# A change to a kernel

A Trainium2 kernel in raw Bass. Each change is traced through the code before it is run; then its result is given, and at the end why.

## The inputs

From the reference program:

~~~python
D_MODEL = 1024
BATCH = 1
SEQ = 512
DEPTH = 2
N_A = max(1, DEPTH // 2)
N_B = DEPTH - N_A
HGRN_HEADS = 8
HGRN_DK = D_MODEL // HGRN_HEADS
HGRN_DV = D_MODEL // HGRN_HEADS
HGRN_FDIM = HGRN_HEADS * HGRN_DK
HGRN_CHUNK = 16
SB_HEADS = 8
SB_HEAD_DIM = 128
SB_DIM = SB_HEADS * SB_HEAD_DIM
SB_QBLOCK = 128
PEER_HEADS = 4
PEER_NKEYS = 128
PEER_N = PEER_NKEYS * PEER_NKEYS
PEER_DK = 256
PEER_TOPK = 16
PEER_TOKEN_BLOCK = 128
NORM_EPS = 1e-6
DEPTH_2 = 1
H_A = 4
DK_A = 128
DV_A = 128
W_A = H_A * DV_A
CONV_W = 4
CHUNK = 64
H_B = 4
R_KV = 128
DV_B = 128
W_B = H_B * DV_B
H_IDX = 8
D_IDX = 64
TOPK_MAX = 256
Q_BLOCK = 128
N_BUCKETS = 32
MAX_EXACT = 16
MAX_DIST = 128
EPS = 1e-6
SPLITS = (3 * W_A, W_A, H_A, H_A, H_B * R_KV, R_KV, W_B, H_IDX * D_IDX, D_IDX, H_IDX)
SPLIT_OFFSETS = (3072 // 2, 2048, 2052, 2056, 2568, 2696, 3208, 3720, 3784)
D_IN = 3792
_drawn_inputs = setup_inputs
def setup_inputs(seed=0):
    out = dict(first_inputs(seed))
    for name, value in second_inputs(seed + 1).items():
        if name != "x":
            out[name + "_2"] = value
    return out
def setup_inputs(seed=0):
    import zlib
    import numpy as np
    out = dict(_drawn_inputs(seed))
    spreads = {}
    factors = {'norm_mix_g': 5.547,
     'norm_ffn_g': 11.333,
     'hgrn_lb_logits': 3.596,
     'hgrn_onorm_g': 7.281,
     'kv_ada_b': 5.399,
     'kv_norm_g': 7.911,
     'final_norm_g': 2.695,
     'b_ada_2': 4.402,
     'g_gdn_2': 27.914,
     'g_kv_2': 8.0,
     'rel_bias_2': 2.828,
     'g_post_2': 10.834}
    for name, (base, spread) in spreads.items():
        noise = np.random.default_rng([zlib.crc32(name.encode()), seed]).standard_normal(out[name].shape)
        drawn = base * np.exp(spread * noise) if base else spread * noise
        out[name] = __import__('jax').numpy.asarray(drawn.astype(out[name].dtype))
    for name, factor in factors.items():
        out[name] = (out[name] * factor).astype(out[name].dtype)
    return out
~~~

## The kernel

This version passes the check below. Parts that the changes do not touch are left out, as marked.

~~~python
from contextlib import ExitStack
import concourse.bass as bass
from concourse import mybir
P = 128
T = 512
NT = T // P
D = 1024
ND = D // P
H = 8
CH = 16
NCH = P // CH
EPS = 1e-6
PH = 4
TOPK = 16
NKEYS = 128
NEXP = NKEYS * NKEYS
SLOTS = PH * TOPK
HA = 4
HB = 4
HI = 8
NSEL = 128
NB = 32
ZR = T + P
LEVELS = 7
NEG = -1.0e30
LOW = -3.0e38
WCOLS = 512
NRING = 3
VCOLS = 256
# ... lines 30 to 36 stand in the diff
ALU = mybir.AluOpType
ACT = mybir.ActivationFunctionType
AX = mybir.AxisListType
VEC = {}
_at = 0
for _name, _n in (("c", 8), ("c_2", 8), ("bias", 136), ("mix_g", 16), ("ffn_g", 16), ("kv_g", 8), ("lb", 16),
                  ("onorm_g", 8), ("pre_g", 8), ("conv", 48), ("gdn_g", 1), ("post_g", 8)):
    VEC[_name] = (_at, _n)
    _at += _n
NVEC = _at
MOD0, MOD1, MODK, MOD2, NMOD = 0, 48, 96, 112, 136
C_ID, C_ONE, C_GE, C_LE, C_LEV = 0, 1, 2, 3, 4
NCONST = C_LEV + LEVELS
class Chain:
    def __init__(self, eng, sem):
        self.eng, self.sem, self.n = eng, sem, 0
    def __call__(self, ins, but=0):
        self.n += 1
        ins.then_inc(self.sem, 1)
        if self.n > but:
            self.eng.wait_ge(self.sem, self.n - but)
def slab_plan():
    def cut(name, layer, n):
        return [(name, layer, [(WCOLS * i, WCOLS)]) for i in range(n)]
    plan = {"hgrn_in": cut("hgrn_w_in", 0, 8),
            "hgrn_out": cut("hgrn_w_out", 0, 2), "peer_q0": cut("peer_w_q", 0, 2), "kv": cut("kv_w", None, 4),
            "sb_q": cut("sb_w_q", 0, 2), "sb_out": cut("sb_w_out", 0, 2), "peer_q1": cut("peer_w_q", 1, 2),
            "in2": [("w_in_2", 0, [(2048, 8), (2568, 128), (3720, 72)])]
                   + [("w_in_2", 0, [(a, WCOLS)]) for a in (3208, 0, 512, 1024, 1536, 2056, 2696)],
            "out2": cut("w_out_2", 0, 2)}
    return plan
def vector_plan():
    wide = [("ada_w", 0, 6), ("ada_w", 1, 6), ("kv_ada_w", None, 2), ("w_ada_2", 0, 3)]
    return [(name, layer, c) for name, layer, n in wide for c in range(0, n * D, VCOLS)]
def program(nc, io, out):
    with ExitStack() as ctx:
        build(nc, io, out, ctx)
def build(nc, io, out, ctx):
    uses = {}
    def sbuf(stack, name, shape, dt=F32):
        uses[name] = uses.get(name, 0) + 1
        if uses[name] > 1:
            name = f"{name}_{uses[name]}"
        return stack.enter_context(nc.sbuf_tensor(name, shape, dt))
    spent = []
    def sems(stack, *names):
        some = [nc.alloc_semaphore(name=n) for n in names]
        stack.callback(spent.extend, some)
        return some
# ... lines 86 to 89 left out
    ps = ctx.enter_context(nc.psum_tensor("ps", [P, 8, 512], F32))
# ... lines 91 to 97 left out
    rows = sbuf(ctx, "rows", [P, 5, D])
    ring = sbuf(ctx, "ring", [P, NRING, ND, WCOLS])
    ident, ones = const[:, C_ID, :], const[:, C_ONE, :]
# ... lines 101 to 110 left out
    w_loaded = sems(ctx, *[f"w_loaded{i}" for i in range(NRING)])
# ... lines 112 to 114 left out
    def load_slab(eng, i):
# ... lines 116 to 120 left out
        to = 0
        for a, n in parts:
            eng.dma_start(ring[:, i % NRING, :, to:to + n], src[:, :, a:a + n]).then_inc(w_loaded[i % NRING], 16)
            to += n
# ... lines 125 to 127 left out
    v_loaded = sems(ctx, *[f"v_loaded{i}" for i in range(NVRING)])
# ... lines 129 to 135 left out
    def project(name, slab_jobs, vectors=(), after=None, beside=None):
# ... lines 137 to 142 left out
        with ExitStack() as st:
            filled, vector_done, part_sum, act_out, dve_out, dve_step, act_step = sems(
# ... lines 145 to 147 left out
            with nc.Block(no_gpsimd_drain=True) as block:
# ... lines 149 to 203 left out
                def _(dve):
                    step = Chain(dve, dve_step)
                    def vector_parts(a, b):
                        for m in range(a, b):
# ... lines 208 to 212 left out
                            acc = psums[:, m % NPART, :]
                            for k in range(ND):
                                one, part = cond[:, k:k + 1], vring[:, i % NVRING, k, :]
                                if k == 0:
                                    ins = nc.vector.tensor_scalar(acc, part, one, None, ALU.mult)
                                else:
                                    dve.wait_ge(part_sum, ND * m + k)
                                    ins = nc.vector.scalar_tensor_tensor(acc, part, one, acc, ALU.mult, ALU.add)
# ... lines 221 to 249 left out
    def copy_out(dst):
        def evac(eng, bank, step):
            src = bank[:, :dst.free_size()] if len(dst.shape) == 2 else bank.rearrange("p (a b) -> p a b", b=dst.shape[2])
            if eng is nc.scalar:
                return eng.activation(dst, src, ACT.Copy)
            return eng.tensor_copy(dst, src)
        return evac
    def func_out(dst, func, scale=1.0):
        def evac(eng, bank, step):
            return eng.activation(dst, bank[:, :dst.free_size()], func, scale=scale)
        return evac
    def norm_to_xT(name, mods, work=None):
        with ExitStack() as st:
# ... lines 263 to 266 left out
            squared, scaled, turned, act_out, dve_out, step_s, root_in, root_mid, root_out = sems(
                st, *[name + x for x in ("_squared", "_scaled", "_turned", "_act_out", "_dve_out", "_step",
                                         "_root_in", "_root_mid", "_root_out")])
            with nc.Block(no_gpsimd_drain=True) as block:
                @block.scalar
                def _(act):
# ... lines 273 to 278 left out
                    for k in range(0, ND, 2):
                        act.wait_ge(turned, k + 1)
                        for i, (to, _, _, shift) in enumerate(mods):
                            nc.scalar.activation(to[:, k, :], ps[:, k, :], ACT.Identity, bias=shift[:, k:k + 1],
                                                 scale=norm_a[:, i, k:k + 1]).then_inc(act_out, 1)
                @block.vector
                def _(dve):
# ... lines 286 to 291 left out
                    for i, (_, gain, scale, _) in enumerate(mods):
                        step(nc.vector.tensor_scalar(norm_a[:, i], scale, 1.0, None, ALU.add))
# ... lines 294 to 297 left out
                    for k in range(1, ND, 2):
                        dve.wait_ge(turned, k + 1)
                        for i, (to, _, _, shift) in enumerate(mods):
                            nc.vector.tensor_scalar(to[:, k, :], ps[:, k, :], norm_a[:, i, k:k + 1], shift[:, k:k + 1],
                                                    ALU.mult, ALU.add).then_inc(dve_out, 1)
                @block.tensor
                def _(pe):
                    for k in range(ND):
                        for t in range(NT):
                            if k == 0:
                                pe.wait_ge(scaled, t + 1)
                            mm = nc.tensor.transpose(ps[:, k, P * t:P * t + P], xn[:, t, P * k:P * k + P], ident)
                        mm.then_inc(turned, 1)
    def add_gated(row):
        def make(t, c0, tmp):
            def evac(eng, bank, step):
                step(eng.tensor_tensor(tmp[:, :], bank[:, :WCOLS], rows[:, row, c0:c0 + WCOLS], ALU.mult))
# ... lines 315 to 317 left out
    def project_back(name, key, row):
        with ExitStack() as st:
            tmp = sbuf(st, name + "_tmp", [P, WCOLS])
            make = add_gated(row)
# ... lines 322 to 324 left out
    def root(act, n, x, root_in, root_mid, root_out):
# ... lines 326 to 328 left out
        nc.scalar.activation(x, x, ACT.Exp, scale=-0.5).then_inc(root_out, 1)
    def turn_to_xT(name, src, gain):
        with ExitStack() as st:
            turned, act_out = sems(st, name + "_turned", name + "_act_out")
            with nc.Block(no_gpsimd_drain=True) as block:
                @block.tensor
                def _(pe):
                    for k in range(ND):
                        for t in range(NT):
                            mm = nc.tensor.transpose(ps[:, k, P * t:P * t + P], src[:, t, P * k:P * k + P], ident)
                        mm.then_inc(turned, 1)
                @block.scalar
                def _(act):
                    for k in range(0, ND, 2):
                        act.wait_ge(turned, k + 1)
                        nc.scalar.activation(xT[:, k, :], ps[:, k, :], ACT.Copy, scale=gain[:, k:k + 1])
# ... lines 345 to 349 left out
    def make_rows():
        with ExitStack() as st:
            gp = sbuf(st, "gp", [P, ND])
            spread = sbuf(st, "spread", [P, 2, ND, P])
            diag_ready, summed, row_out, gp_ready = sems(st, "diag_ready", "summed", "row_out", "gp_ready")
            cols = [mod[:, MOD0 + 16:MOD0 + 24], mod[:, MOD0 + 40:MOD0 + 48],
                    mod[:, MOD1 + 16:MOD1 + 24], mod[:, MOD1 + 40:MOD1 + 48], gp[:]]
            with nc.Block(no_gpsimd_drain=True) as block:
                @block.vector
                def _(dve):
                    nc.vector.tensor_tensor(gp[:], mod[:, MOD2 + 16:MOD2 + 24], v("post_g"), ALU.mult).then_inc(gp_ready, 1)
                    dve.wait_ge(gp_ready, 1)
                    for i, col in enumerate(cols):
                        if i >= 2:
                            dve.wait_ge(summed, i - 1)
                        nc.vector.tensor_tensor(spread[:, i % 2], ident.unsqueeze(1).broadcast_to([P, ND, P]),
                                                col.unsqueeze(2).broadcast_to([P, ND, P]), ALU.mult).then_inc(diag_ready, 1)
                @block.tensor
                def _(pe):
                    for i in range(len(cols)):
                        pe.wait_ge(diag_ready, i + 1)
# ... lines 371 to 377 left out
                def _(act):
                    for i in range(len(cols)):
                        act.wait_ge(summed, i + 1)
                        nc.scalar.activation(rows[:, i, :], ps[:, 2 * (i % 2):2 * (i % 2) + 2, :].rearrange("p a b -> p (a b)"),
                                             ACT.Copy).then_inc(row_out, 1)
    def hgrn(q_all, f_all, v_all, g_all):
        def tile3(n, name):
            if n < 4:
                return xT[:, 2 * n:2 * n + 2, :].rearrange("p a b -> p (a b)").rearrange("p (h x) -> p h x", h=H)
            if n < 9:
                return rows[:, n - 4, :].rearrange("p (h x) -> p h x", h=H)
            return sbuf(stk, name, [P, H, P])[:]
        stk = ExitStack()
        with stk:
# ... lines 392 to 405 left out
            (gates_ready, log_ready, cum_ready, dif_ready, exp_ready, reach_ready, qg_ready, scored, masked, turned,
             kend_out, o_done, o_out, st_done, state_ready, gated, dve_s, root_in, root_mid, root_out) = sems(stk, *["hg_s_" + x for x in (
# ... lines 408 to 414 left out
            with nc.Block(no_gpsimd_drain=True) as block:
                @block.scalar
                def _(act):
                    act.wait_ge(gates_ready, 1)
                    for t, k in schedule:
# ... lines 420 to 424 left out
                        elif k == EXPS:
                            act.wait_ge(cum_ready, t + 1)
                            nc.scalar.activation(qd[p], cum, ACT.Exp).then_inc(exp_ready, 1)
                            nc.scalar.activation(kd[p], cum, ACT.Exp, scale=-1.0).then_inc(exp_ready, 1)
                            act.wait_ge(dif_ready, t + 1)
                            nc.scalar.activation(ke[p], ke[p], ACT.Exp).then_inc(exp_ready, 1)
                        elif k == TURN and t < NT - 1:
# ... lines 432 to 434 left out
                            nc.scalar.activation(kend, bank2(2), ACT.Copy).then_inc(kend_out, 1)
                        elif k == OUT:
                            act.wait_ge(o_done, t + 1)
                            nc.scalar.activation(o[t], bank2(4), ACT.Copy).then_inc(o_out, 1)
# ... lines 439 to 442 left out
                def _(pe):
                    for t, k in schedule:
# ... lines 445 to 456 left out
                        elif k == TURN and t < NT - 1:
# ... lines 458 to 460 left out
                            for a in range(H):
                                mm = nc.tensor.transpose(ps[:, 2 + a // 4, P * (a % 4):P * (a % 4) + P],
                                                         reach[NCH % NR][:, a, :], ident)
# ... lines 464 to 484 left out
                def _(dve):
                    step = Chain(dve, dve_s)
# ... lines 487 to 496 left out
                    for t, k in schedule:
# ... lines 498 to 517 left out
                        elif REACH <= k <= REACH + NCH:
# ... lines 519 to 522 left out
                            if c == NCH and t == NT - 1:
                                continue
# ... lines 525 to 551 left out
                            dve.wait_ge(st_done, t + 1)
                            if t:
                                dve.wait_ge(o_done, t + 1)
                                step(vec_e.tensor_tensor(state, state, pd[:, :, NCH:NCH + 1].broadcast_to([P, H, P]), ALU.mult))
                                vec_e.tensor_tensor(state, state, bank2(6), ALU.add).then_inc(state_ready, 1)
                            else:
                                vec_e.tensor_copy(state, bank2(6)).then_inc(state_ready, 1)
                        elif k == SUM:
                            dve.wait_ge(o_out, 2 * t + 2)
                            step(vec_e.tensor_reduce(ss[:], sq[t], AX.X, ALU.add))
                            vec_e.tensor_scalar(ss[:], ss[:], 1.0 / P, EPS, ALU.mult, ALU.add).then_inc(root_in, 1)
                        elif k == GATE:
                            dve.wait_ge(root_out, t + 1)
                            step(vec_e.tensor_tensor(o[t], o[t], ss[:].unsqueeze(2).broadcast_to([P, H, P]), ALU.mult))
                            if t < NT - 1:
                                dve.wait_ge(st_done, t + 1)
                            vec_e.tensor_tensor(head(v_all[:, t, :]), o[t], head(g_all[:, t, :]), ALU.mult).then_inc(gated, 1)
                            dve.wait_ge(gated, t + 1)
    def peer(l, row):
        with ExitStack() as st:
            xk = sbuf(st, "xk", [P, NT, D])
            norm_to_xT(f"p{l}", [(xT, v("ffn_g", 8 * l, 8), mod[:, 48 * l + 32:48 * l + 40], mod[:, 48 * l + 24:48 * l + 32])], work=xk)
            qr = sbuf(st, "qr", [P, 2 * PH, T])
            f = first_of[f"peer_q{l}"]
            keys = sbuf(st, "keys", [P, 2 * PH, NKEYS])
            sc = rows[:, 0, :].rearrange("p (g n) -> p g n", g=2 * PH)
            hot = sbuf(st, "hot", [P, SLOTS, TOPK])
            cand = hot[:].rearrange("p (h k) i -> p h (k i)", h=PH)
            iota16 = sbuf(st, "iota16", [P, TOPK])
            top = sbuf(st, "top", [P, 2 * PH, TOPK])
            topi = sbuf(st, "topi", [P, 2 * PH, TOPK], U32)
            topf = sbuf(st, "topf", [P, 2 * PH, TOPK])
            best = sbuf(st, "best", [P, PH, TOPK])
            flat = sbuf(st, "flat", [P, PH, TOPK], U32)
            part_i = sbuf(st, "part_i", [P, SLOTS], U32)
            part_f = sbuf(st, "part_f", [P, SLOTS])
            e1 = sbuf(st, "e1", [P, SLOTS])
            e2 = sbuf(st, "e2", [P, SLOTS])
            psum4 = sbuf(st, "psum4", [P, PH])
            idx = sbuf(st, "idx", [P, 2, SLOTS], U32)
            gate = sbuf(st, "gate", [P, 2, SLOTS])
            hid = sbuf(st, "hid", [P, 2, SLOTS])
            gelu_of = sbuf(st, "gelu", [P, NDIAG])
# ... lines 595 to 619 stand in the diff
                return a + 1 if t == 0 else PH + t
            def route(t, step):
                ve = nc.vector
                pieces = []
                def take():
                    if t == 0:
                        step.eng.wait_ge(iota_ready, 1)
                    step.eng.wait_ge(scored, t + 1)
                    ve.tensor_copy(sc.rearrange("p g n -> p (g n)"),
                                   ps[:, 0:2, :].rearrange("p a b -> p (a b)")).then_inc(taken, 1)
                    step.eng.wait_ge(taken, t + 1)
                pieces.append(take)
                def top16(some):
                    last = len(some) - 1
                    for i, (vals, best_v, best_i) in enumerate(some):
                        step(ve.max(best_v[:, 0:8], vals), but=last)
                    for i, (vals, best_v, best_i) in enumerate(some):
                        step(ve.max_index(best_i[:, 0:8], best_v[:, 0:8], vals), but=last)
                    for i, (vals, best_v, best_i) in enumerate(some):
                        step(ve.match_replace(vals, best_v[:, 0:8], vals, LOW), but=last)
                    for i, (vals, best_v, best_i) in enumerate(some):
                        step(ve.max(best_v[:, 8:16], vals), but=last)
                    for i, (vals, best_v, best_i) in enumerate(some):
                        step(ve.max_index(best_i[:, 8:16], best_v[:, 8:16], vals), but=last - i)
                square = [P, TOPK, TOPK]
                def halves(a):
                    top16([(sc[:, g, :], top[:, g, :], topi[:, g, :]) for g in (2 * a, 2 * a + 1)])
                def pairs(a):
                    step(ve.tensor_copy(topf[:, 2 * a:2 * a + 2, :], topi[:, 2 * a:2 * a + 2, :]), but=1)
                    step(ve.tensor_tensor(cand[:, a, :].rearrange("p (i j) -> p i j", j=TOPK),
                                          top[:, 2 * a, :].unsqueeze(2).broadcast_to(square),
                                          top[:, 2 * a + 1, :].unsqueeze(1).broadcast_to(square), ALU.add))
                    top16([(cand[:, a, :], best[:, a, :], flat[:, a, :])])
                def name(a):
                    own = slice(TOPK * a, TOPK * a + TOPK)
                    for s, dst in ((0, e1), (1, e2)):
                        if s == 0:
                            step(ve.tensor_scalar(part_i[:, own], flat[:, a, :], 4, None, ALU.logical_shift_right))
                        else:
                            step(ve.tensor_scalar(part_i[:, own], flat[:, a, :], TOPK - 1, None, ALU.bitwise_and))
                        step(ve.tensor_copy(part_f[:, own], part_i[:, own]))
                        step(ve.tensor_tensor(hot[:, own, :], part_f[:, own].unsqueeze(2).broadcast_to(square),
                                              iota16[:].unsqueeze(1).broadcast_to(square), ALU.is_equal))
# ... lines 663 to 673 left out
                def softmax(a, b):
                    step.eng.wait_ge(exps, shared_by(t, a))
                    step(ve.tensor_reduce(psum4[:, a:b], heads_of(a, b), AX.X, ALU.add))
                    step(ve.reciprocal(psum4[:, a:b], psum4[:, a:b]))
                    ve.tensor_tensor(heads_of(a, b), heads_of(a, b), psum4[:, a:b].unsqueeze(2).broadcast_to([P, b - a, TOPK]),
                                     ALU.mult).then_inc(shared, 1)
                if t == 0:
                    for a in range(PH):
                        pieces += [lambda a=a: halves(a), lambda a=a: pairs(a), lambda a=a: name(a), lambda a=a: shift(a, a + 1),
                                   lambda a=a: softmax(a, a + 1)]
                else:
                    for a in range(PH):
                        pieces += [lambda a=a: halves(a), lambda a=a: pairs(a), lambda a=a: name(a)]
                    pieces += [lambda: shift(0, PH), lambda: softmax(0, PH)]
                return pieces
            FIRST = 6
            LATER = 1 + 3 * PH + 2
            piece_slots = {0: [k for k in range(1, SLOTS, 2)], 1: [4 * i + 1 for i in range(LATER)]}
            def exps_after(t):
                slots = {}
                if t == 0:
                    for a in range(1, PH):
                        slots[piece_slots[0][5 * (a - 1) + 3]] = (0, a)
                    at = piece_slots[0][5 * (PH - 1) + LATER - 2]
# ... lines 698 to 702 left out
            with nc.Block() as block:
                @block.sync
                def _(sp):
                    sp.dma_start(keys[:], io["keysT"][l].rearrange("g k n -> k g n")).then_inc(keys_loaded, 16)
                    for g in range(2):
                        sp.wait_ge(made, made_at[4 + PH * (g + 1) - 1] + 1)
                        load_slab(sp, f + g + NRING)
                    sp.wait_ge(keys_loaded, 16)
                @block.tensor
                def _(pe):
                    def scores(t):
                        if t:
                            pe.wait_ge(taken, t)
                        for g in range(2 * PH):
                            mm = nc.tensor.matmul(ps[:, g // 4, P * (g % 4):P * (g % 4) + P],
                                                  qr[:, g, P * t:P * t + P], keys[:, g, :], start=True, stop=True)
                        mm.then_inc(scored, 1)
                    def make(m, j):
                        if j >= 2:
                            pe.wait_ge(made_out, j - 1)
                        bank = 6 + j % 2
                        if m < 2:
                            pe.wait_ge(w_loaded[(f + m) % NRING], w_parts[f + m])
                            for i in range(PH):
                                for k in range(ND):
                                    mm = nc.tensor.matmul(ps[:, bank, P * i:P * i + P], slab(f + m)[:, k, P * i:P * i + P],
                                                          xT[:, k, 0:P], start=(k == 0), stop=(k == ND - 1))
                        elif 4 <= m < queries_by:
                            g = m - 4
                            for k in range(ND):
                                mm = nc.tensor.matmul(ps[:, bank, 0:T - P], slab(f + g // PH)[:, k, P * (g % PH):P * (g % PH) + P],
                                                      xT[:, k, P:T], start=(k == 0), stop=(k == ND - 1))
                        else:
                            n = m - 2 if m < 4 else m - queries_by + 2
                            for i in range(4):
                                mm = nc.tensor.transpose(ps[:, bank, P * i:P * i + P],
                                                         xT[:, 4 * (n % 2) + i, P * (n // 2):P * (n // 2) + P], ident)
                        mm.then_inc(made, 1)
                    make(0, 0)
                    make(1, 1)
                    pe.wait_ge(keys_loaded, 16)
                    pe.wait_ge(made_out, 2)
                    scores(0)
# ... lines 746 to 764 stand in the diff
                    nc.gpsimd.iota(iota16[:], [[1, TOPK]], base=0, channel_multiplier=0,
                                   allow_small_or_imprecise_dtypes=True).then_inc(iota_ready, 1)
                    for n, (t, k) in enumerate(order):
# ... lines 768 to 774 stand in the diff
                        ).then_inc(landed[n % GRING], 16)
                @block.scalar
                def _(act):
                    def exp_gates(t, a):
                        a0, a1 = groups(t)[a]
                        act.wait_ge(best_ready, shared_by(t, a))
                        part = gate[:, t % 2, TOPK * a0:TOPK * a1]
                        nc.scalar.activation(part, part, ACT.Exp).then_inc(exps, 1)
                    def take(m, j):
                        act.wait_ge(made, j + 1)
                        bank = 6 + j % 2
                        if m < 2:
                            dst, src = qr[:, PH * m:PH * m + PH, 0:P], ps[:, bank, :].rearrange("p (j x) -> p j x", j=PH)
                        elif 4 <= m < queries_by:
                            dst, src = qr[:, m - 4, P:T], ps[:, bank, 0:T - P]
                        else:
# ... lines 791 to 799 stand in the diff
                            act.wait_ge(shared, shared_by(t, k // TOPK))
                        act.wait_ge(dotted, n + 1)
                        nc.scalar.activation(gelu_of[:, i:i + 1], hid[:, t % 2, k:k + 1], ACT.Gelu).then_inc(gelu_done, 1)
# ... lines 803 to 825 stand in the diff
                    pieces = pieces[FIRST:]
                    for n, (t, k) in enumerate(order):
                        if k == 0:
                            pieces += route(t + 1, step) if t < NT - 1 else []
                            dve.wait_ge(made_out, made_at[rows_by[t] + 1] + 1 if t else rows_by[t] + 2)
                        row_in = got[:, n % GRING, 0, :]
                        dve.wait_ge(landed[n % GRING], 16 * (n // GRING + 1))
                        nc.vector.tensor_tensor_reduce(row_in, row_in, xk[:, t, :], 1.0, 0.0, ALU.mult, ALU.add,
# ... lines 834 to 840 stand in the diff
        off = [0, 512, 1024, 896]
        wide = [T - P * n for n in range(NT)]
        total = sum(wide)
        with ExitStack() as st:
            z, e, sp_ = (sbuf(st, "sb_" + x, [P, 2, total]) for x in ("z", "e", "sp"))
            keep = sbuf(st, "sb_keep", [P, total], I32)
            (made, z_out, keep_ready, small, logs, sp_ready, cs_done, z_sum, weights, o_done, o_out, dve_s, act_s) = sems(
                st, *["sb_s_" + x for x in ("made", "z_out", "keep", "small", "logs", "sp", "cs", "sum", "weights",
                                            "o_done", "o_out", "dve", "act")])
            def strip(b, n, m=None):
                m = n if m is None else m
                a = off[n] + P * (m - n)
                bank, at = a // 512, a % 512
                return ps[:, b + bank, at:at + wide[m]]
            def part(x, n, m=None):
                m = n if m is None else m
                return x[:, off[n] + P * (m - n):off[n] + P * (m - n) + wide[m]]
            def three(b):
                return ps[:, b:b + 3, :].rearrange("p a b -> p (a b)")[:, 0:total]
            with nc.Block(no_gpsimd_drain=True) as block:
                @block.tensor
                def _(pe):
                    def products(a):
                        if a:
                            pe.wait_ge(z_out, a)
                        for n in range(NT):
                            mm = nc.tensor.matmul(strip(0, n), k_all[:, a, P * n:P * n + P], q_in[:, a, P * n:T],
                                                  start=True, stop=True)
                        mm.then_inc(made, 1)
                    def sums(a):
                        pe.wait_ge(sp_ready, a + 1)
                        if a:
                            pe.wait_ge(z_sum, a)
                        for n in range(NT):
                            for m in range(n, NT):
                                mm = nc.tensor.matmul(strip(3, n, m), suffix if m == n else ones, part(sp_[:, a % 2], m),
                                                      start=(m == n), stop=(m == NT - 1))
                        mm.then_inc(cs_done, 1)
                    def outputs(a):
                        pe.wait_ge(weights, a + 1)
                        if a >= 2:
                            pe.wait_ge(o_out, a - 1)
                        for n in range(NT):
                            mm = nc.tensor.matmul(ps[:, 6 + a % 2, P * n:T], vs_all[:, n, P * a:P * a + P], part(e[:, a % 2], n),
# ... lines 885 to 895 left out
                def _(act):
                    def finish(a):
                        act.wait_ge(z_sum, a + 1)
                        nc.scalar.activation(e[:, a % 2], e[:, a % 2], ACT.Exp).then_inc(weights, 1)
                    def take(a):
                        act.wait_ge(o_done, a + 1)
                        nc.scalar.activation(xT[:, a, :], ps[:, 6 + a % 2, :], ACT.Copy).then_inc(o_out, 1)
                    for a in range(H):
# ... lines 904 to 908 left out
                        nc.scalar.activation(sp_[:, a % 2], sp_[:, a % 2], ACT.Exp, scale=-1.0).then_inc(small, 1)
                        act.wait_ge(small, 2 * a + 2)
                        nc.scalar.activation(sp_[:, a % 2], sp_[:, a % 2], ACT.Ln, bias=1.0).then_inc(logs, 1)
                        if a:
                            finish(a - 1)
                        if a >= 2:
                            take(a - 2)
                    finish(H - 1)
# ... lines 917 to 919 left out
                def _(dve):
                    step = Chain(dve, dve_s)
# ... lines 922 to 946 left out
    def second_block():
        with ExitStack() as st:
# ... lines 949 to 951 left out
            loaded, squared, root_in, root_mid, root_out = sems(st, "fn_loaded", "fn_squared", "fn_root_in", "fn_root_mid", "fn_root_out")
# ... lines 953 to 972 left out
        with ExitStack() as st:
# ... lines 974 to 978 left out
            with ExitStack() as st2:
# ... lines 980 to 987 left out
                brow = rows[:, 0:3, :].rearrange("p a b -> p (a b)")[:, 0:HB * ZR].rearrange("p (h z) -> p h z", h=HB)
                scratch = nc.dram_tensor("bias_rows", [P, HB, ZR], F32).ap()
                brow_stored, bias_loaded = sems(st2, "brow_stored", "bias_loaded")
# ... lines 991 to 998 left out
    def in_second(qkv, z_a, z_b, ba, q_b, iq, ik, ckv, ckvT, iw, score, raw, tap, wik, gain_b, bias, brow, scratch,
# ... lines 1000 to 1002 left out
        with ExitStack() as st:
            row_loaded, loaded, wide_ready, brow_done, brow_out = sems(
# ... lines 1005 to 1008 left out
            with nc.Block(no_gpsimd_drain=True) as block:
# ... lines 1010 to 1026 left out
                def _(act):
                    act.wait_ge(brow_done, 1)
                    for a in range(HB):
                        for g in range(2):
                            nc.scalar.activation(brow[:, a, ZR // 2 * g:ZR // 2 * (g + 1)], ps[:, 2 * a + g, 0:ZR // 2],
                                                 ACT.Copy).then_inc(brow_out, 1)
# ... lines 1033 to 1058 left out
        with ExitStack() as st:
            made, squared, normed, ckv_turned, dve_s, root_in, root_mid, root_out = sems(
# ... lines 1061 to 1063 left out
            with nc.Block(no_gpsimd_drain=True) as block:
# ... lines 1065 to 1069 left out
                def _(pe):
# ... lines 1071 to 1075 left out
                    for t in range(NT):
                        mm = nc.tensor.transpose(ps[:, 2, P * t:P * t + P], ckv[:, t, :], ident)
                    mm.then_inc(ckv_turned, 1)
                @block.vector
                def _(dve):
                    step = Chain(dve, dve_s)
# ... lines 1082 to 1092 left out
                def _(act):
# ... lines 1094 to 1096 left out
                    nc.scalar.activation(ik[:, 1, :], ps[:, 1, :], ACT.Copy)
                    act.wait_ge(ckv_turned, 1)
                    nc.scalar.activation(ckvT[:], ps[:, 2, :], ACT.Copy)
# ... lines 1100 to 1110 left out
    def search(st, iq, ik, iw, score, njobs):
        rel = sbuf(st, "rel", [P, 2, T])
        m8 = sbuf(st, "m8", [P, NT, 8])
        pair_made, rel_out, rel_used, best8, dve_s = sems(st, "pair_made", "rel_out", "rel_used", "best8", "search_dve")
# ... lines 1115 to 1133 left out
        def dve_piece(dve, n):
            if not chains:
                chains.append(Chain(dve, dve_s))
# ... lines 1137 to 1173 left out
    def sparse(z_b, q_b, ckv, ckvT, score, bias, bias_loaded):
        with ExitStack() as st:
            w_uv = sbuf(st, "w_uv", [P, HB, P])
            heads = lambda x: x.rearrange("p a b -> p (a b)").rearrange("p (h t) -> p h t", h=HB)
            prs = [heads(rows[:, 0:2, :]), sbuf(st, "pr", [P, HB, T])[:]]
            prT = rows[:, 2:4, :].rearrange("p a b -> p (a b)").rearrange("p (j x) -> p j x", j=NT)
# ... lines 1180 to 1182 left out
            (loaded, logit, logit_done, logit_out, neg_ready, probs, p_ready, pT_done, pT_out, o_done, o_out, uv_done, uv_out,
             dve_s) = sems(st, *["sp_s_" + x for x in (
# ... lines 1185 to 1189 left out
            with nc.Block(no_gpsimd_drain=True) as block:
# ... lines 1191 to 1195 left out
                def _(pe):
                    pe.wait_ge(loaded, 16)
                    for t, k in schedule:
# ... lines 1199 to 1206 left out
                        elif k == TURN:
# ... lines 1208 to 1210 left out
                            for j in range(t + 1):
                                for a in range(HB):
                                    mm = nc.tensor.transpose(ps[:, 4 + j, P * a:P * a + P], pr[:, a, P * j:P * j + P], ident)
# ... lines 1214 to 1225 left out
                def _(act):
                    for t, k in schedule:
# ... lines 1228 to 1233 left out
                        elif k == TURN:
# ... lines 1235 to 1237 left out
                            nc.scalar.activation(prT[:, 0:t + 1, :], ps[:, 4:5 + t, :], ACT.Copy).then_inc(pT_out, 1)
                        elif k == SUM:
# ... lines 1240 to 1242 left out
                            nc.scalar.activation(oT[:].rearrange("p h t -> p (h t)"), ps[:, 4, :], ACT.Copy).then_inc(o_out, 1)
                @block.vector
                def _(dve):
                    step = Chain(dve, dve_s)
# ... lines 1247 to 1272 left out
    def delta(qkv, z_a, ba, gain_b):
        with ExitStack() as st:
# ... lines 1275 to 1280 left out
            pre_ready, pre_act, gc_done, dve_s, act_s = sems(st, "dl_pre", "dl_pre_act", "dl_gc", "dl_pre_dve", "dl_pre_acts")
            with nc.Block(no_gpsimd_drain=True) as block:
                @block.vector
                def _(dve):
                    step = Chain(dve, dve_s)
# ... lines 1286 to 1304 left out
                def _(act):
                    nc.scalar.activation(beta[:], ba[:, :, 0:4], ACT.Exp, scale=-1.0).then_inc(pre_act, 1)
                    nc.scalar.activation(egc[:, 0, :], gain_b[:, 128:132], ACT.Exp).then_inc(pre_act, 1)
                    act.wait_ge(pre_ready, 2)
                    nc.scalar.activation(gt[:], gt[:], ACT.Exp, scale=-1.0).then_inc(pre_act, 1)
# ... lines 1310 to 1322 left out
            spare = [rows[:, i // 2, 512 * (i % 2):512 * (i % 2) + 512] for i in range(8)] + [free_slot[:, k, :] for k in range(ND)]
# ... lines 1324 to 1332 left out
            signals = ("out", "raw", "gb", "row", "exps", "arg", "sq", "ek_in", "tok", "nT", "nT_out", "la", "c", "y", "x",
                       "yc", "z", "w", "wT", "u", "vn", "o", "s", "o_out", "on", "oT", "root_in", "root_mid", "root_out",
                       "mm", "mixed", "scaled", "ready")
            sigs = [dict(zip(signals, sems(st, *[f"dl{p}_s_{x}" for x in signals]))) for p in range(2)]
            state_ready, dve_s2, stored = sems(st, "dl_state_ready", "dl_step", "stored")
# ... lines 1338 to 1352 left out
            with nc.Block(no_gpsimd_drain=True) as block:
                @block.tensor
                def _(pe):
# ... lines 1356 to 1359 left out
                    def turn(t, b, x):
                        for a in range(HA):
                            mm = nc.tensor.transpose(bank(t, b)[:, a, :], x[:, a, :], ident)
                        return mm
                    for t, k in schedule:
# ... lines 1365 to 1371 left out
                        elif k == ROW:
# ... lines 1373 to 1375 left out
                            mm.then_inc(sg["row"], 1)
# ... lines 1377 to 1381 left out
                        elif k == LA:
                            pe.wait_ge(sg["nT_out"], 3 * (u + 1))
                            pe.wait_ge(sg["exps"], 3 * (u + 1))
# ... lines 1385 to 1438 left out
                def _(act):
                    nc.scalar.preload_act_table_set("natural_log_exp_and_others")
                    for t, k in schedule:
# ... lines 1442 to 1448 left out
                        elif k == EXPS:
                            act.wait_ge(sg["ek_in"], u + 1)
                            nc.scalar.activation(tl["erow"], bank(t, 3), ACT.Exp).then_inc(sg["exps"], 1)
                            nc.scalar.activation(tl["decay"], tl["low"], ACT.Exp).then_inc(sg["exps"], 1)
                            nc.scalar.activation(tl["ekl"], tl["ekl"], ACT.Exp).then_inc(sg["exps"], 1)
                        elif k == NORM:
                            root(act, 3 * u, tl["ss"], sg["root_in"], sg["root_mid"], sg["root_out"])
                        elif k == TURN:
                            act.wait_ge(sg["nT"], u + 1)
                            for b, x in enumerate(("qnT", "knT", "kbT")):
                                nc.scalar.activation(tl[x], bank(t, b), ACT.Copy).then_inc(sg["nT_out"], 1)
                        elif k in LEVEL and LEVEL[k][0] == "y":
# ... lines 1461 to 1464 left out
                            nc.scalar.activation(tl["yc"], bank(t, 1), ACT.Copy).then_inc(sg["yc"], 1)
                        elif k == W and t:
                            act.wait_ge(sg["w"], u if t % 2 == 0 else u + 1)
                            nc.scalar.activation(tl["wT"], bank(t, 1), ACT.Copy, scale=-1.0).then_inc(sg["wT"], 1)
                        elif k == U:
                            act.wait_ge(sg["u"], u + 1)
                            nc.scalar.activation(tl["vn"], bank(t, 2), ACT.Copy).then_inc(sg["vn"], 1)
                        elif k == OUT:
                            act.wait_ge(sg["o"], u + 1)
                            nc.scalar.activation(tl["o"], bank(t, 0), ACT.Copy).then_inc(sg["o_out"], 1)
# ... lines 1475 to 1477 left out
                        elif k in (MIX + 1, MIX + 3):
# ... lines 1479 to 1481 left out
                            nc.scalar.activation(mixed, bank(t, 2 * part), ACT.Copy).then_inc(sg["mixed"], 1)
# ... lines 1483 to 1493 left out
                def _(dve):
# ... lines 1495 to 1497 left out
                    eye = ident.unsqueeze(1).broadcast_to([P, HA, P])
                    step(ve.memset(sets[0]["low"], NEG))
                    step(ve.memset(sets[1]["low"], NEG))
                    for t, k in schedule:
# ... lines 1502 to 1504 left out
                        elif k == SQUARE:
                            dve.wait_ge(sg["row"], u + 1)
# ... lines 1507 to 1524 left out
                        elif k == TURN:
                            dve.wait_ge(sg["tok"], u + 1)
                            ve.tensor_tensor(tl["kbg"], tl["xt"], col3(egc[:, t, :]), ALU.mult)
                            dve.wait_ge(sg["exps"], 3 * (u + 1))
                            ve.tensor_tensor(tl["kg"], tl["kn"], col3(tl["ekl"]), ALU.mult)
                        elif k == LA:
# ... lines 1531 to 1534 left out
                            step(ve.tensor_tensor(tl["xt"], eye, tl["ct"], ALU.subtract))
                            ve.tensor_tensor(tl["at"], bank(t, 0), tl["decay"], ALU.mult)
                            ve.tensor_tensor(tl["qnT"], tl["qnT"], tl["erow"], ALU.mult)
                        elif k == EYE:
                            dve.wait_ge(sg["y"], L * u + 1)
                            ve.tensor_tensor(tl["xn"], eye, bank(t, 1), ALU.subtract).then_inc(sg["x"], 1)
# ... lines 1541 to 1578 left out
                        elif k == FINAL:
                            dve.wait_ge(sg["root_out"], 3 * u + 3)
                            halves = [x.rearrange("p h x -> p (h x)") for x in (tl["lt"], tl["decay"])]
                            for i, x in enumerate(halves):
                                ve.scalar_tensor_tensor(x, x, tl["mss"][:, 0:1], rows[:, 4, 512 * i:512 * i + 512], ALU.mult,
# ... lines 1584 to 1587 left out
    def first_loads():
        with ExitStack() as st:
            e = sbuf(st, "pre_e", [P, 2, 16])
            m = sbuf(st, "pre_m", [P, H])
            loaded, h_loaded, shifted, powers, dve_s, act_s = sems(
                st, "loaded", "h_loaded", "shifted", "powers", "pre_dve", "pre_act")
            with nc.Block(no_gpsimd_drain=True) as block:
# ... lines 1595 to 1607 left out
                def _(act):
                    act.wait_ge(loaded, 48)
                    nc.scalar.activation(e[:, 0, :], v("c", 0, 16), ACT.Exp, scale=-1.0).then_inc(powers, 1)
# ... lines 1611 to 1613 left out
                def _(dve):
                    step = Chain(dve, dve_s)
# ... lines 1616 to 1660 left out
    peer(0, 1)
    recycle()
    with ExitStack() as st:
        k_all = sbuf(st, "k_all", [P, H, T])
        vs_all = sbuf(st, "vs_all", [P, NT, D])
        with ExitStack() as st2:
            qs_all = sbuf(st2, "qs_all", [P, H, T])
            with ExitStack() as st3:
# ... lines 1669 to 1672 left out
                project("kv", [(f + g, [(by_column(P * j), "act", copy_out(k_all[:, 4 * g + j, :])) for j in range(4)])
# ... lines 1674 to 1676 left out
                        + [(fq + g, [(by_column(P * j, xq), "act",
                                      func_out(qs_all[:, 4 * g + j, :], ACT.Copy, float(P) ** -0.5))
# ... lines 1679 to 1681 left out
    peer(1, 3)
    recycle()
    second_block()
def kernel(**inputs):
# ... lines 1686 to 1702 left out
    arrays["keysT"] = np.ascontiguousarray(a["peer_subkeys"].reshape(2, 2 * PH, NKEYS, P).transpose(0, 1, 3, 2))
# ... lines 1704 to 1725 left out
~~~

## The check

Each version is built for the chip and then run in the instruction-level simulator with its race detector on. The run must end, and the outputs must be finite and agree with the reference within bounds. A version can fail by a data race, a semaphore race, a deadlock, NaN or inf, wrong values, a read of memory that it has not written, or a refusal by the build. The simulator fills memory that was never written with NaN and refuses most reads of bytes that still belong to an earlier tile.

## Change 1, to the kernel above

~~~diff
--- before.py
+++ after.py
@@ -30,7 +30,8 @@
 NVRING = 3
 NPART = 8
 GRING = 6
-NDIAG = 3
+NDIAG = 4
+HALF = P // 2
 F32 = mybir.dt.float32
 I32 = mybir.dt.int32
 U32 = mybir.dt.uint32
@@ -595,25 +596,26 @@
             weight_of = sbuf(st, "w", [P, NDIAG])
             acc = sbuf(st, "acc", [P, D])
             got = sbuf(st, "got", [P, GRING, 2, D])
-            diag = sbuf(st, "diag", [P, NDIAG, P])
+            diag = sbuf(st, "diag", [P, NDIAG, HALF])
+            eye2 = sbuf(st, "eye2", [P, HALF])
             landed = sems(st, *[f"landed{l}_{i}" for i in range(GRING)])
             (keys_loaded, made, made_out, scored, taken, routed, dotted, gelu_done, w_done, diag_ready, used_pe, sum_out, best_ready,
-             exps, shared, dve_s, iota_ready) = sems(st, *[f"peer{l}_" + x for x in (
+             exps, shared, dve_s, iota_ready, moved, eye_ready) = sems(st, *[f"peer{l}_" + x for x in (
                 "keys", "made", "made_out", "scored", "taken", "routed", "dotted", "gelu", "w", "diag", "used_pe", "sum_out", "best",
-                "exps", "shared", "dve", "iota")])
+                "exps", "shared", "dve", "iota", "moved", "eye")])
             table = io["peer_uv"].rearrange("l n d -> (l n) d")
             order = [(t, k) for t in range(NT) for k in range(SLOTS)]
             made_after = {}
             for m in range(2 * PH):
-                made_after[3 * m + 2] = 4 + m
+                made_after[4 * m + 1] = 4 + m
             for m in range(2 * (NT - 1)):
-                made_after[3 * m + 3] = 4 + 2 * PH + m
+                made_after[4 * m + 3] = 4 + 2 * PH + m
             queries_by = 4 + 2 * PH
             rows_by = [2] + [queries_by + 2 * (t - 1) for t in range(1, NT)]
             made_at = {}
             for k in sorted(made_after):
                 made_at[made_after[k]] = len(made_at) + 4
-            SCORE_1 = 3 * (2 * PH - 1) + 5
+            SCORE_1 = 4 * (2 * PH - 1) + 3
             def groups(t):
                 return [(a, a + 1) for a in range(PH)] if t == 0 else [(0, PH)]
             def shared_by(t, a):
@@ -746,19 +748,25 @@
                     make(2, 2)
                     make(3, 3)
                     for n, (t, k) in enumerate(order):
-                        if k == 0 and t >= 2:
-                            pe.wait_ge(sum_out, t - 1)
+                        if k % 2 == 0:
+                            continue
+                        if k == 1 and t:
+                            pe.wait_ge(sum_out, 2 * t)
                         pe.wait_ge(diag_ready, n + 1)
                         for g in range(2):
-                            mm = nc.tensor.matmul(ps[:, 2 + 2 * (t % 2) + g, :], diag[:, n % NDIAG, :], got[:, n % GRING, 1, 512 * g:512 * g + 512],
-                                                  start=(k == 0), stop=(k == SLOTS - 1))
+                            for s in range(2):
+                                for i in range(2):
+                                    rows_i, to = slice(HALF * i, HALF * i + HALF), HALF * (i ^ s)
+                                    mm = nc.tensor.matmul(ps[to:to + HALF, 2 + 2 * i + g, :], diag[rows_i, (n - 1 + s) % NDIAG, :],
+                                                          got[rows_i, (n - 1 + s) % GRING, 1, 512 * g:512 * g + 512],
+                                                          start=(k == 1), stop=(k == SLOTS - 1))
                         mm.then_inc(used_pe, 1)
                         if t == 0 and k in made_after:
                             make(made_after[k], made_at[made_after[k]])
                         if t == 0 and k == SCORE_1:
                             pe.wait_ge(made_out, made_at[queries_by - 1] + 1)
                             scores(1)
-                        if 0 < t < NT - 1 and k == 0:
+                        if 0 < t < NT - 1 and k == 1:
                             scores(t + 1)
                 @block.gpsimd
                 def _(pool):
@@ -768,7 +776,7 @@
                         if k % TOPK == 0:
                             pool.wait_ge(routed, PH * t + k // TOPK + 1)
                         if n >= GRING:
-                            pool.wait_ge(used_pe, n - GRING + 1)
+                            pool.wait_ge(used_pe, (n - GRING) // 2 + 1)
                         nc.gpsimd.indirect_dma_start(
                             out=got[:, n % GRING].rearrange("p a d -> p (a d)"), out_offset=None, in_=table,
                             in_offset=bass.IndirectOffsetOnAxis(ap=idx[:, t % 2, k:k + 1], axis=0),
@@ -791,9 +799,16 @@
                             n = m - 2 if m < 4 else m - queries_by + 2
                             dst, src = xk[:, n // 2, 512 * (n % 2):512 * (n % 2) + 512], ps[:, bank, :]
                         nc.scalar.activation(dst, src, ACT.Copy).then_inc(made_out, 1)
+                    def move(t):
+                        act.wait_ge(used_pe, SLOTS // 2 * (t + 1))
+                        for i in range(2):
+                            here, there = slice(HALF * i, HALF * i + HALF), slice(HALF - HALF * i, P - HALF * i)
+                            nc.scalar.activation(acc[here, :], ps[there, 2 + 2 * i:4 + 2 * i, :].rearrange("p a b -> p (a b)"),
+                                                 ACT.Copy).then_inc(moved, 1)
                     for m in range(4):
                         take(m, m)
                     exp_gates(0, 0)
+                    act.wait_ge(eye_ready, 1)
                     for n, (t, k) in enumerate(order):
                         i = n % NDIAG
                         if k % TOPK == 0 and (t == 0 or k == 0):
@@ -803,23 +818,29 @@
                         act.wait_ge(gelu_done, n + 1)
                         nc.scalar.activation(weight_of[:, i:i + 1], gelu_of[:, i:i + 1], ACT.Copy, scale=gate[:, t % 2, k:k + 1]).then_inc(w_done, 1)
                         if n >= NDIAG:
-                            act.wait_ge(used_pe, n - NDIAG + 1)
+                            act.wait_ge(used_pe, (n - NDIAG) // 2 + 1)
                         act.wait_ge(w_done, n + 1)
-                        nc.scalar.activation(diag[:, i, :], ident, ACT.Copy, scale=weight_of[:, i:i + 1]).then_inc(diag_ready, 1)
+                        nc.scalar.activation(diag[:, i, :], eye2[:], ACT.Copy, scale=weight_of[:, i:i + 1]).then_inc(diag_ready, 1)
+                        if t and k == 1:
+                            move(t - 1)
                         if t == 0 and k in made_after:
                             take(made_after[k], made_at[made_after[k]])
                         if k in exps_after(t):
                             exp_gates(*exps_after(t)[k])
+                    move(NT - 1)
                 @block.vector
                 def _(dve):
                     step = Chain(dve, dve_s)
                     def finish(t):
-                        bank = 2 + 2 * (t % 2)
-                        dve.wait_ge(used_pe, SLOTS * (t + 1))
-                        nc.vector.tensor_tensor(acc[:], ps[:, bank:bank + 2, :].rearrange("p a b -> p (a b)"), rows[:, row, :],
-                                                ALU.mult).then_inc(sum_out, 1)
-                        dve.wait_ge(sum_out, t + 1)
+                        dve.wait_ge(moved, 2 * (t + 1))
+                        for i in range(2):
+                            here = slice(HALF * i, HALF * i + HALF)
+                            nc.vector.tensor_tensor(acc[here, :], ps[here, 2 + 2 * i:4 + 2 * i, :].rearrange("p a b -> p (a b)"),
+                                                    acc[here, :], ALU.add).then_inc(sum_out, 1)
+                        dve.wait_ge(sum_out, 2 * (t + 1))
+                        step(nc.vector.tensor_tensor(acc[:], acc[:], rows[:, row, :], ALU.mult))
                         step(nc.vector.tensor_tensor(h[:, t, :], h[:, t, :], acc[:], ALU.add))
+                    nc.vector.tensor_tensor(eye2[:], ident[:, 0:HALF], ident[:, HALF:P], ALU.add).then_inc(eye_ready, 1)
                     pieces = route(0, step)
                     for piece in pieces[:FIRST]:
                         piece()
@@ -834,7 +855,7 @@
                                                        hid[:, t % 2, k:k + 1]).then_inc(dotted, 1)
                         if pieces and k in piece_slots[min(t, 1)]:
                             pieces.pop(0)()
-                        if t and k == 3:
+                        if t and k == 2:
                             finish(t - 1)
                     finish(NT - 1)
     def stick_breaking(k_all, vs_all, q_in):
~~~

### Trace

1. The diff, hunk by hunk.
   - `NDIAG` goes from 3 to 4, and `HALF = 64` is new.
   - `diag` becomes [P, 4, 64], `eye2` [P, 64] is new, and semaphores `moved` and `eye_ready` are new. The `made_after` slots become 4m+1 and 4m+3, and `SCORE_1` becomes 31.
   - PE: even k is skipped. At k == 1 with t > 0 it waits `sum_out >= 2*t`. Eight 64x64 matmuls go into banks 2 to 5. `scores(t + 1)` moves from k == 0 to k == 1.
   - Pool: the ring wait becomes `(n - GRING) // 2 + 1`.
   - ACT: `move(t)` copies PSUM halves into `acc`; `diag` is built from `eye2`; the reuse wait counts pairs.
   - DVE: `finish` adds a half from PSUM and a half from `acc`, raising `sum_out` twice, then multiplies and adds into `h`. `eye2` is made first. `finish(t - 1)` runs at k == 2 instead of 3.

2. Space and first writes. `diag` shrinks from 1536 to 1024 bytes per partition, and `eye2` adds 256, so the total does not grow by any useful amount. `eye2` is written by DVE with `.then_inc(eye_ready, 1)` before `route(0, step)`. ACT reads it only after `act.wait_ge(eye_ready, 1)`. Row p of `eye2` holds a 1 at column p mod 64, so `diag[rows_i, ...]` is the 64x64 diagonal of the weights of token half i.

3. Do the tiles collide in PSUM? Row half i writes banks 2+2i+g, so row half 0 uses banks 2 and 3 and row half 1 uses banks 4 and 5. The Trainium skill's PSUM page forbids two row tiles in one bank at once and allows different column tiles. Here i = 0 writes partitions 0–63 for s = 0 and 64–127 for s = 1; i = 1 writes 64–127, then 0–63. The `start=(k == 1)` of each matmul clears only its own bank and its own two quadrants, so no open partial sum is lost. This closes on `to = HALF * (i ^ s)` with bank `2 + 2 * i + g`.

4. Does the arithmetic reassemble? Banks 2–3 hold even slots of tokens 0–63 on partitions 0–63 and odd slots of those tokens on 64–127. Banks 4–5 hold even slots of tokens 64–127 on 64–127 and odd slots on 0–63. `move` for i = 0 has `there` = 64:128 and reads banks 2–3 into `acc[0:64]`; for i = 1, `there` = 0:64 reads banks 4–5 into `acc[64:128]`. `finish` adds `ps[here, ...]`, the even slots. The `tensor_tensor` has one PSUM input, which VectorE allows. The sum is complete.

5. Ring and diagonal reuse. After pair j, `used_pe` = j+1. Gather n = 6 waits for 1, and slot 0 was read by pair 0. n = 7 waits for (1)//2+1 = 1, and slot 1 is also in pair 0. n = 255 waits for 249//2+1 = 125, and slot 249 is in pair 124. `diag` at n = 4 waits for 1; at n = 5 for 1; both match. A pair needs n-1 and n, both inside rings of 6 and 4, so nothing starves.

6. Tile 0 making. The keys of `made_after` are 1, 5, …, 29 and 3, 7, …, 23: fourteen distinct odd values, so the PE skip loses none. `made_at` runs from 4 to 17, with m = 11 last at k = 29. `scores(1)` at k = 31 waits `made_out` 18, raised by ACT's `take` at k = 29.

7. Does DVE's `take` for tile 1 meet `scores(1)`? `route(0)` has 1 + 5*4 = 21 pieces; six run early, leaving 15 for slots 1, 3, …, 29. The sixteenth slot, k = 31, runs `take` of `route(1)`, which waits `scored >= 2`. PE reaches `scores(1)` after `diag_ready` 32, which needs `dotted` 32, and DVE issues that dot product before the piece. `softmax` for a = 1 was popped at k = 9, so ACT is not held either. Tile 0 passes.

8. State at the start of tile 1. `route(1)` has `LATER` = 1 + 12 + 2 = 15 pieces, popped at k = 31 through 59, so `pieces` is empty at the end of tile 0. At t = 1, k = 0, `pieces += route(t + 1, step)` puts `route(2)`, whose first entry is `take`, at the head.

9. Tile 1 on DVE. `piece_slots[1]` is `[4 * i + 1 ...]`, so its first slot is k = 1. There, after the dot product of n = 65, DVE pops `take`, which runs `step.eng.wait_ge(scored, t + 1)` with t = 2: `scored >= 3`. Only `scores(0)` and `scores(1)` have run, so `scored` is 2. DVE stops at that wait. `finish(0)` is reached only at `if t and k == 2`, one trip later.

10. Who supplies the third `scored`? PE calls `scores(2)` at `if 0 < t < NT - 1 and k == 1` with t = 1. That line follows the wait and the eight matmuls of the same trip. At the head of the trip stands `if k == 1 and t: pe.wait_ge(sum_out, 2 * t)`, so PE needs `sum_out >= 2`.

11. Who supplies `sum_out`? Its only printed increments are the two adds in `finish`. For value 2, `finish(0)` must run on DVE at t = 1, k = 2. DVE is held at k = 1 by `scored >= 3`. PE is held at k = 1 by `sum_out >= 2`. Each engine's waits sit in its own in-order stream, so neither can pass.

12. Could ACT break the cycle? ACT at n = 65 builds `diag`, then runs `move(0)` on `used_pe >= 32`, which pair 31 has already satisfied. That raises `moved` to 2, but only `finish(0)` consumes it. ACT then needs `dotted` 67 at k = 2, which DVE never issues. Pool needs `used_pe` 33 for n = 70 (64//2+1) and stops too. Nothing else raises `scored` or `sum_out`.

13. Did the old order avoid it? Tile 1 had no `sum_out` wait at all (`t >= 2`), because sums alternated between banks 2–3 and 4–5; `scores(2)` then followed freely. At tile 2 the wait was for 1, raised at k = 3 of tile 1. Sharing banks 2–5 in every tile brought the wait ahead of `scores`.

14. Remaining places. `acc` is rewritten by `move(t)` only after tile t's matmuls, which need dot products DVE issues after the `step` waits of `finish(t - 1)`; that ordering would hold. The left-out lines 663 to 673 lie inside `route` after `take` and do not bear on the cycle.

15. Weighing. The halves, banks and ring counts are consistent, and no earlier fault appears in tile 0. The DVE–PE cycle in tile 1 of the first `peer` call is certain on every schedule: `take` waits for `scored` 3, behind a PE wait for `sum_out` 2 that only a later DVE trip can raise. The forecast is a deadlock.

Verdict before the run: it deadlocks (chance of passing: 2 in 100).

### Result

The version deadlocked.

~~~text
DeadlockException: Deadlock detected!
simulate(): machine quiescent with 8 timeline(s) still parked — deadlock:
  Core 0: DVE waits for PE, PE waits for DVE.
  Core 0: DVE is stuck at I-8376 (TensorCopy, kernel.py:630): peer0_scored (Sem186) is 2 and must be >= 3. PE I-3961 (Matmult, kernel.py:719) would add 1, but comes 16 instructions after I-3944, where PE is stuck; 1 more instruction would add to it.
  Core 0: PE is stuck at I-3944 (EventSemaphore, just before kernel.py:760): peer0_sum_out (Sem194) is 0 and must be >= 2. DVE I-8381 (TensorTensor, kernel.py:838) would add 1, but comes 4 instructions after I-8376, where DVE is stuck; 7 more instructions would add to it.
  Core 0: ACT is stuck at I-6381 (Activation, kernel.py:817): peer0_dotted (Sem189) is 66 and must be >= 67. DVE I-19250 (ISA, kernel.py:854) would add 1, but comes 3 instructions after I-8376, where DVE is stuck; 189 more instructions would add to it.
  Core 0: SP is stuck at I-9293 (EventSemaphore, just after kernel.py:124): barrier_Pool_Activation_PE_DVE_SP_release (Sem97) is 0 and must be >= 1. PL I-9296 (EventSemaphore, just before kernel.py:88) would add 4, but comes 386 instructions after I-5112, where PL is stuck; 18 more instructions would add to it.
  Core 0: PL is stuck at I-5112 (RegisterMove, just before kernel.py:780): peer0_used_pe (Sem193) is 32 and must be >= 33. PE I-3952 (Matmult, kernel.py:760) would add 1, but comes 8 instructions after I-3944, where
~~~

## Trying a fix

Steps 9 to 11 found it: DVE at `peer0_scored` 2 of 3, PE at `peer0_sum_out` 0 of 2. `scores(t + 1)` can precede that wait; it writes banks 0 and 1 only and has its own `taken` wait, so the guard on banks 2 to 5 stays.

~~~diff
--- before.py
+++ after.py
@@ -751,4 +751,6 @@
                         if k % 2 == 0:
                             continue
+                        if 0 < t < NT - 1 and k == 1:
+                            scores(t + 1)
                         if k == 1 and t:
                             pe.wait_ge(sum_out, 2 * t)
@@ -767,6 +769,4 @@
                             pe.wait_ge(made_out, made_at[queries_by - 1] + 1)
                             scores(1)
-                        if 0 < t < NT - 1 and k == 1:
-                            scores(t + 1)
                 @block.gpsimd
                 def _(pool):
~~~

In tile 1 `scores(2)` needs only `taken` 2, raised in tile 0; DVE then leaves `take` and reaches `finish(0)`, whose `moved` 2 ACT supplies after pair 31. Tile 2 follows the same order with `scores(3)`, and tile 3 has no scores. No buffer or count changes. The remaining risk is a fault in the half-array sums or in `acc`, which no run has yet reached; the orders and partitions traced there hold, so a pass is likely. Chance of passing: 87 in 100.

The patched version passed the check.

The run confirms that the cycle is gone and the outputs agree; the patched version was not run on a chip. The patch cures the fault and gives up no part of the change. Calling `scores(t + 1)` at k == 0, ahead of `continue`, would be another place.

The forecast's "which no run has yet reached" is too wide: in the failing run tile 0's matmuls and `move(0)` had been issued; `finish(0)` had not.

## Why change 1 failed

The rule comes from the code and the message: a wait must not precede, on its own engine, work that another engine needs before it can release that wait.

Before the change, alternating banks protected these lines. Tile 1 had no drain wait, and from tile 2 on the wait asked for a drain made one tile earlier.

A chip would hang as well, by the code: the two semaphore waits block each other there too.

The trace in hindsight. Steps 8 to 11 decided it, and step 12's stops of ACT and Pool are confirmed by the message.

Recounted and holding: `made_at` 4 to 17, with m = 11 at k = 29; 21 pieces less six, 15 slots up to k = 29; `LATER` = 15.

Step 8's "popped at k = 31 through 59" holds: tile 0 uses consecutive odd slots, and fifteen from 31 end at 59; the list `piece_slots[1]`, used from tile 1 on, ends at 57.

The failing run reached tile 1, so tile 0's making and ring waits did not hang. The patched version keeps the tiling and the `move` sums unchanged, and its outputs agree, which bears out steps 3 and 4.

To carry over. When a change adds or moves a wait, such as one for the drain of accumulator banks that consecutive tiles now share, check that the engine which releases it does not first wait, directly or through another engine, for work queued behind that wait.
